# A change to a kernel

A Trainium2 kernel in raw Bass. Each change is traced through the code before it is run; then its result is given, and at the end why.

## The inputs

From the reference program:

~~~python
D_MODEL = 1024
BATCH = 1
SEQ = 512
DEPTH = 1
CHUNK = 64
EPS = 1e-6
D_RNN = 1024
RNN_BLOCKS = 8
RNN_BW = D_RNN // RNN_BLOCKS
CONV_W = 4
RG_C = 8.0
GLA_HEADS = 4
GLA_DK = 128
GLA_DV = 256
GLA_RANK = 16
GLA_TAU = 16.0
N_EXPERTS = 128
TOP_K = 8
D_EXPERT = 256
D_SHARED = 256
ROUTED_SCALE = 2.5
MOE_BLOCK = 64
IN_SPLITS = (D_RNN, D_RNN, GLA_HEADS * GLA_DK, GLA_HEADS * GLA_DK, GLA_HEADS * GLA_DV, GLA_HEADS * GLA_DV, GLA_RANK, D_MODEL, D_MODEL)
N_IN = 2 * D_RNN + 2 * GLA_HEADS * GLA_DK + 2 * GLA_HEADS * GLA_DV + GLA_RANK + 2 * D_MODEL
kernel_name = 'hybrid_rglru_gla_moe_adaln_encoder'
_drawn_inputs = setup_inputs
def setup_inputs(seed: int = 0) -> dict:
    key = jax.random.key(seed)
    ks = jax.random.split(key, 32)
    L, D = DEPTH, D_MODEL
    def nrm(k, shape, scale):
        return jax.random.normal(k, shape, jnp.float32) * scale
    def gain(k, shape):
        return 1.0 + 0.02 * jax.random.normal(k, shape, jnp.float32)
    a_pow = jax.random.uniform(ks[12], (L, D_RNN), jnp.float32, minval=0.9, maxval=0.999)
    a0 = a_pow ** (1.0 / RG_C)
    rg_lambda = jnp.log(a0) - jnp.log1p(-a0)
    return {
        'x': nrm(ks[0], (BATCH, SEQ, D), 1.0),
        'c': nrm(ks[1], (BATCH, D), 1.0),
        'ada_w': nrm(ks[2], (L, D, 6 * D), 0.5 * D ** -0.5),
        'ada_b': nrm(ks[3], (L, 6 * D), 0.02),
        'norm1_g': gain(ks[4], (L, D)),
        'w_in': nrm(ks[5], (L, D, N_IN), D ** -0.5),
        'conv_w': nrm(ks[6], (L, CONV_W, D_RNN), CONV_W ** -0.5),
        'conv_b': nrm(ks[7], (L, D_RNN), 0.02),
        'rg_wa': nrm(ks[8], (L, RNN_BLOCKS, RNN_BW, RNN_BW), RNN_BW ** -0.5),
        'rg_ba': nrm(ks[9], (L, D_RNN), 0.02),
        'rg_wx': nrm(ks[10], (L, RNN_BLOCKS, RNN_BW, RNN_BW), RNN_BW ** -0.5),
        'rg_bx': nrm(ks[11], (L, D_RNN), 0.02),
        'rg_lambda': rg_lambda,
        'gla_w_up': nrm(ks[13], (L, GLA_RANK, GLA_HEADS * GLA_DK), GLA_RANK ** -0.5),
        'gla_b_up': nrm(ks[14], (L, GLA_HEADS * GLA_DK), 0.02),
        'gla_norm_g': gain(ks[15], (L, GLA_HEADS, GLA_DV)),
        'w_branch_a': nrm(ks[16], (L, D_RNN, D), D_RNN ** -0.5),
        'w_branch_b': nrm(ks[17], (L, GLA_HEADS * GLA_DV, D), (GLA_HEADS * GLA_DV) ** -0.5),
        'w_out': nrm(ks[18], (L, D, D), D ** -0.5),
        'norm2_g': gain(ks[19], (L, D)),
        'router_w': nrm(ks[20], (L, D, N_EXPERTS), D ** -0.5),
        'router_b': nrm(ks[21], (L, N_EXPERTS), 0.01),
        'exp_w_gu': nrm(ks[22], (L, N_EXPERTS, D, 2 * D_EXPERT), D ** -0.5),
        'exp_w_down': nrm(ks[23], (L, N_EXPERTS, D_EXPERT, D), D_EXPERT ** -0.5),
        'shared_w_gu': nrm(ks[24], (L, D, 2 * D_SHARED), D ** -0.5),
        'shared_w_down': nrm(ks[25], (L, D_SHARED, D), D_SHARED ** -0.5),
        'final_g': gain(ks[26], (D,)),
    }
def setup_inputs(seed=0):
    import zlib
    import numpy as np
    out = dict(_drawn_inputs(seed))
    spreads = {}
    factors = {'norm1_g': 3.348,
     'rg_ba': 49.061,
     'rg_bx': 37.958,
     'gla_b_up': 7.915,
     'gla_norm_g': 22.325,
     'final_g': 7.63,
     'conv_b': 4.903,
     'norm2_g': 6.638,
     'router_b': 4.176}
    for name, (base, spread) in spreads.items():
        noise = np.random.default_rng([zlib.crc32(name.encode()), seed]).standard_normal(out[name].shape)
        drawn = base * np.exp(spread * noise) if base else spread * noise
        out[name] = __import__('jax').numpy.asarray(drawn.astype(out[name].dtype))
    for name, factor in factors.items():
        out[name] = (out[name] * factor).astype(out[name].dtype)
    return out
~~~

## The kernel

This version passes the check below. Parts that the changes do not touch are left out, as marked.

~~~python
from contextlib import ExitStack
import concourse.bass as bass
from concourse import mybir
ALU = mybir.AluOpType
ACT = mybir.ActivationFunctionType
F32 = mybir.dt.float32
BF16 = mybir.dt.bfloat16
U32 = mybir.dt.uint32
AX_X = mybir.AxisListType.X
P = 128
T = 512
TT = T // P
D = 1024
KT = D // P
NC = 512
CHUNK = 64
NCHUNK = T // CHUNK
HEADS = 4
DK = 128
DV = 256
RANK = 16
RNN_BLOCKS = 8
CONV_W = 4
RG_C = 8.0
EPS = 1e-6
E = 128
TOP_K = 8
DE = 256
MOE_BLOCKS = (T * TOP_K - E) // P + E
UNROLL, SPAN = 3, 6
SPANS = -(-MOE_BLOCKS // (UNROLL * SPAN))
TABLE = SPANS * SPAN * UNROLL + UNROLL
ROUTED_SCALE = 2.5
BANKS = 8
W_RX, W_RG, W_Q, W_K, W_V, W_OG, W_LR, W_GA, W_GB = 0, 1024, 2048, 2560, 3072, 4096, 5120, 5136, 6160
# ... lines 36 to 70 left out
def layer_program(nc, x, c, ada_w, ada_b, norm1_g, w_in, conv_w, conv_b, rg_wa, rg_ba, rg_wx, rg_bx,
# ... lines 72 to 74 left out
    J = {name: n for n, (name, _) in enumerate(jobs)}
    emptied_by = [engine for _, engine in jobs]
    emptied_n = [emptied_by[:n + 1].count(emptied_by[n]) for n in range(len(jobs))]
    with ExitStack() as ctx:
        def sb(name, shape, dt=F32, where=ctx):
            return where.enter_context(nc.sbuf_tensor(name, shape, dt))
        def sem(name):
            return ctx.enter_context(nc.semaphore(name))
        psum = ctx.enter_context(nc.psum_tensor("psum", [P, BANKS, NC], F32))
        u2_dram = nc.dram_tensor("u2_rows", (T, D), F32, kind="Internal").ap()
        sum_dram = nc.dram_tensor("expert_sum", (T + P, D), F32, kind="Internal").ap()
# ... lines 86 to 129 left out
        CW, CB, BA, BX, LAM, GN = 0, 32, 40, 48, 56, 64
        mix.close()
        moe = ExitStack()
        w_gu = sb("w_gu", [P, UNROLL, KT, 2 * DE], F32, moe)
        w_dn = sb("w_dn", [P, UNROLL, 2, D], F32, moe)
        u2T = sb("u2T", [P, KT, T], F32, moe)
        xg = sb("xg", [P, UNROLL, D], F32, moe)
        xT = sb("xT", [P, KT, P], F32, moe)
        y_rows = sb("y_rows", [P, D], F32, moe)
        router = sb("router", [P, KT, E], F32, moe)
# ... lines 140 to 156 left out
        got = sb("got", [P, 8], F32, moe)
        row_idx = sb("row_idx", [P, UNROLL, 1], U32, moe)
        order_of = mods[0:1, 4, 0:TABLE].bitcast(U32)
        fresh_of = mods[0:1, 5, 0:TABLE].bitcast(U32)
        add_idx = sb("add_idx", [P, UNROLL, 1], U32, moe)
        live_count = sb("live_count", [1, 1], U32, moe)
        row_w = sb("row_w", [P, UNROLL], F32, moe)
        gate_h = sel[:, 0:2].rearrange("p a n -> p (a n)")
        h_tok = sel[:, 2:4].rearrange("p a n -> p (a n)")
        hT = mask[:, 0:2]
        live_row = xT[0:1, 0:2].rearrange("p a n -> p (a n)")[:, 0:TABLE]
        expert_row = xT[0:1, 2:4].rearrange("p a n -> p (a n)")
        fresh_row = xT[0:1, 4:6].rearrange("p a n -> p (a n)")
        sgate = xT[:, 0:2].rearrange("p a n -> p (a n)")
        sum_tok = u2T[:, :, :].rearrange("p (t a) n -> p t (a n)", a=2)
        moe.close()
# ... lines 173 to 218 left out
        xg_zero = sem("xg_zero")
        w_loaded = [sem(f"w_loaded{s}") for s in range(UNROLL)]
        pick_ready = sem("pick_ready")
        idx_psum = sem("idx_psum")
        idx_ready = sem("idx_ready")
        gathered = [sem(f"gathered{s}") for s in range(UNROLL)]
        xT_psum = sem("xT_psum")
        xT_ready = sem("xT_ready")
        gu_done = sem("gu_done")
        silu_done = sem("silu_done")
        h_ready = sem("h_ready")
        hT_psum = sem("hT_psum")
        hT_ready = sem("hT_ready")
# ... lines 232 to 243 left out
        def bank(name):
            return psum[:, J[name] % BANKS, :]
        def wait_job(eng, name):
            eng.wait_ge(job_done, J[name] + 1)
        def wait_emptied(eng, name):
            n = J[name]
            eng.wait_ge(act_emptied if emptied_by[n] == "act" else dve_emptied, emptied_n[n])
        class Own:
            def __init__(self, eng, s):
                self.eng, self.s, self.n = eng, s, 0
            def __call__(self, ins):
                self.n += 1
                ins.then_inc(self.s, 1)
            def settle(self):
                self.eng.wait_ge(self.s, self.n)
        wl = w_in[0]
        k_major = lambda w: w.rearrange("(k p) n -> p k n", p=P)
        chunks = [(("ada", i), k_major(ada_w[0])[:, :, i * NC:(i + 1) * NC], ("ada", i)) for i in range(4)]
        chunks += [(("v", n), k_major(wl)[:, :, W_V + n * NC:W_V + (n + 1) * NC], ("v", n, TT - 1)) for n in range(2)]
        chunks += [("k", k_major(wl)[:, :, W_K:W_K + NC], ("k", TT - 1)),
                   ("q", k_major(wl)[:, :, W_Q:W_Q + NC], ("q", HEADS - 1))]
        for name, col in (("rg", W_RG), ("og", W_OG)):
            chunks += [((name, n), k_major(wl)[:, :, col + n * NC:col + (n + 1) * NC], (name, 4 * n + 3)) for n in range(2)]
        for n in range(2):
            chunks += [(("rx", n), k_major(wl)[:, :, W_RX + n * NC:W_RX + (n + 1) * NC], ("rx", 4 * n + 3))]
            chunks += [(("ada", i), k_major(ada_w[0])[:, :, i * NC:(i + 1) * NC], ("ada", i)) for i in range(4 + 4 * n, 8 + 4 * n)]
        for gate, y, col, w in (("gb", "yb", W_GB, w_branch_b), ("ga", "ya", W_GA, w_branch_a)):
            for n in range(2):
                chunks += [((gate, n), k_major(wl)[:, :, col + n * NC:col + (n + 1) * NC], (gate, 4 * n + 3)),
                           ((y, n), k_major(w[0])[:, :, n * NC:(n + 1) * NC], (y, 4 * n + 3))]
        chunks += [(("out", n), k_major(w_out[0])[:, :, n * NC:(n + 1) * NC], ("out", n, TT - 1)) for n in range(2)]
        chunks += [("sgu", k_major(shared_w_gu[0]), ("sgu", TT - 1))]
        chunks += [("sdown", shared_w_down[0].rearrange("(j p) n -> p j n", p=P), ("sdown", 1, TT - 1))]
        C = {name: n for n, (name, _, _) in enumerate(chunks)}
        def chunk(name):
            return ring[:, C[name] % 2]
        def wait_chunk(eng, name):
            eng.wait_ge(chunk_in[C[name] % 2], 16 * (C[name] // 2 + 1))
        sdown_w = ring[:, C["sdown"] % 2, 0:4].rearrange("p (j a) n -> p j (a n)", j=2)
        sh_tok = ring[:, C["sdown"] % 2, 4:6].rearrange("p a (t n) -> p (a t) n", n=DE)
        shT = ring[:, C["sdown"] % 2, 6:8]
        expert_gu = exp_w_gu[0].rearrange("e (p k) f -> e p k f", k=KT)
        expert_dn = exp_w_down[0].rearrange("e (j p) n -> e p j n", p=P)
        x_rows = x[0].rearrange("(t p) d -> p t d", p=P)
        SMALL = 7
        GU, HT, IDX, Y0 = 2, 3, 4, 5
        moe_bank = lambda n: psum[:, n, :]
        def live_blocks(eng, ask=True):
            with eng.Fori(0, SPANS) as span:
                live_span = eng.value_load(live_of[0:1, bass.ds(span * (SPAN * UNROLL), 1)], min_val=0, max_val=1)
                with eng.If(live_span > 0):
                    with eng.Fori(0, SPAN) as group:
                        i = span * SPAN + group
                        for s in range(UNROLL):
                            b = i * UNROLL + s
                            if not ask:
                                yield i, s, b
                                continue
                            live = eng.value_load(live_of[0:1, bass.ds(b, 1)], min_val=0, max_val=1)
                            with eng.If(live > 0):
                                yield i, s, b
                    eng.nop()
        block = ctx.enter_context(nc.Block())
        @block.sync
        def _(sp):
            for n, (name, src, _) in enumerate(chunks):
                if n >= 2:
                    wait_job(sp, chunks[n - 2][2])
                dst = sdown_w if name == "sdown" else ring[:, n % 2]
                sp.dma_start(dst, src).then_inc(chunk_in[n % 2], 16)
            wait_job(sp, ("out", 1, TT - 1))
            wait_emptied(sp, ("out", 1, TT - 1))
            sp.wait_ge(tables_ready, 1)
            def load_expert(b, s, done=None):
                live = sp.value_load(live_of[0:1, bass.ds(b, 1)], min_val=0, max_val=1)
                with sp.If(live > 0):
                    e = sp.value_load(expert_of[0:1, bass.ds(b, 1)], min_val=0, max_val=E - 1)
                    if done is not None:
                        sp.wait_ge(y_psum, done)
                    fresh = sp.value_load(fresh_of[0:1, bass.ds(b, 1)], min_val=0, max_val=1)
                    order = sp.value_load(order_of[0:1, bass.ds(b, 1)], min_val=0, max_val=E)
                    place = order % UNROLL
                    sp.dma_start(w_gu[:, bass.ds(place, 1)].rearrange("p o k f -> p (o k) f"), expert_gu[bass.ds(e, 1)].rearrange("o p k f -> p (o k) f"),
                                 cond=fresh > 0, bounds_check="skip_entire_dma").then_inc(w_loaded[s], 16)
                    sp.dma_start(w_dn[:, bass.ds(place, 1)].rearrange("p o j n -> p (o j) n"), expert_dn[bass.ds(e, 1)].rearrange("o p j n -> p (o j) n"),
                                 cond=fresh > 0, bounds_check="skip_entire_dma").then_inc(w_loaded[s], 16)
            for b in range(UNROLL):
                load_expert(b, b)
            for i, s, b in live_blocks(sp, ask=False):
                load_expert(b + UNROLL, s, 2 * b + 4)
            sp.wait_ge(experts_done, 1)
            sp.dma_start(sum_tok, sum_dram[0:T].rearrange("(t p) d -> p t d", p=P)).then_inc(sum_in, 16)
# ... lines 336 to 340 left out
        def _(pool):
            count = Own(pool, pool_own)
            def own(ins):
                count(ins)
                count.settle()
# ... lines 346 to 379 left out
            def step(n):
                if not isinstance(n, int) or n > 0:
                    pool.wait_ge(step_done, n)
                pool.tensor_tensor(step_word[:], ones[0:1, 0:1], ones[0:1, 0:1], ALU.mult).then_inc(step_done, 1)
            def gather(b, s, n):
                pool.wait_ge(idx_ready, b + 1)
                step(n)
                pool.indirect_dma_start(xg[:, s], None, u2_dram, bass.IndirectOffsetOnAxis(row_idx[:, s], 0),
                                        bounds_check=T - 1, oob_is_err=False).then_inc(gathered[s], 16)
            gather(0, 0, 0)
            gather(1, 1, 1)
            for i, s, b in live_blocks(pool):
                pool.wait_ge(xT_psum, 2 * b + 2)
                gather(b + 2, (s + 2) % UNROLL, 2 * b + 2)
                pool.wait_ge(scattered, 16 * b + 16)
                pool.wait_ge(y_ready, 2 * b + 4)
# ... lines 396 to 404 left out
        def _(act):
# ... lines 406 to 420 left out
            act.wait_ge(small_in, 16 * SMALL)
            act.activation(c_col[:], c_col[:], ACT.Silu).then_inc(c_ready, 1)
            act.wait_ge(x_in, 16)
            for t in range(TT):
# ... lines 425 to 479 left out
            for j in range(KT):
# ... lines 481 to 483 left out
                if j < 4:
                    wait_job(act, ("ss", HEADS - 1))
                act.activation(tmpT[:, j % 4], bank(("og", j)), ACT.Silu).then_inc(act_emptied, 1)
            for n in range(2):
                for q in range(4):
# ... lines 489 to 515 left out
            act.wait_ge(h_res, TT)
            act.dma_start(router[:], k_major(router_w[0])).then_inc(router_in, 16)
            act.dma_start(bias_row[:], router_b.broadcast_to([P, E])).then_inc(router_in, 16)
            for t in range(TT):
                act.wait_ge(h_res, TT + t + 1)
                act.activation(xT[:].rearrange("p k n -> p (k n)"), x_tok[:, t], ACT.Square, accum_out=stat[:, 4 + t:5 + t]).then_inc(sums2, 1)
                act.wait_ge(sums2, t + 1)
                act.activation(rstd[:, 4 + t:5 + t], stat[:, 4 + t:5 + t], ACT.Sqrt, bias=eps[:], scale=1.0 / D).then_inc(roots2, 1)
            for t in range(TT):
                act.wait_ge(u2_ready, t + 1)
                act.dma_start(u2_dram.rearrange("(t p) d -> p t d", p=P)[:, t], tmp_tok[:, t % 2]).then_inc(u2_out[t % 2], 16)
                for g in range(2):
                    wait_job(act, ("u2T", t, g))
                    act.activation(u2T[:, 4 * g:4 * g + 4, t * P:(t + 1) * P], bank(("u2T", t, g)).rearrange("p (k n) -> p k n", k=4), ACT.Copy).then_inc(act_emptied, 1)
            for t in range(TT):
                wait_job(act, ("router", t))
                act.activation(scores[:, t], bank(("router", t))[:, 0:E], ACT.Sigmoid).then_inc(act_emptied, 1)
            act.dma_start(row_a[:], final_g.rearrange("(o d) -> o d", o=1).broadcast_to([P, D])).then_inc(fg_in, 16)
            for t in range(TT):
                wait_job(act, ("sgu", t))
                if t:
                    wait_emptied(act, ("sgu", t - 1))
                act.activation(sgate, bank(("sgu", t))[:, 0:DE], ACT.Silu).then_inc(sgate_ready, 1)
            for t in range(TT):
                wait_job(act, ("shT", t))
                act.activation(shT[:, :, t * P:(t + 1) * P], bank(("shT", t))[:, 0:2 * P].rearrange("p (j n) -> p j n", j=2), ACT.Copy).then_inc(act_emptied, 1)
            for n in range(2):
                for t in range(TT):
                    wait_job(act, ("sdown", n, t))
                    act.activation(sum_tok[:, t, n * NC:(n + 1) * NC], bank(("sdown", n, t)), ACT.Copy).then_inc(act_emptied, 1)
            wait_emptied(act, ("sdown", 1, TT - 1))
            act.dma_start(sum_dram[0:T].rearrange("(t p) d -> p t d", p=P), sum_tok).then_inc(sum_started, 16)
            def turned_rows(n):
                for g in range(2):
                    act.wait_ge(xT_psum, 2 * n + 1 + g)
                    act.activation(xT[:, 4 * g:4 * g + 4], moe_bank(g).rearrange("p (k n) -> p k n", k=4), ACT.Copy).then_inc(xT_ready, 1)
            turned_rows(0)
            act.wait_ge(tables_ready, 1)
            act.nop().then_inc(y_ready, 2)
            for i, s, b in live_blocks(act):
                act.wait_ge(gu_done, b + 1)
                act.wait_ge(h_ready, b + 1)
                act.activation(gate_h, moe_bank(GU)[:, 0:DE], ACT.Silu).then_inc(silu_done, 1)
                turned_rows(b + 1)
                act.wait_ge(idx_ready, b + 1)
                act.wait_ge(scattered, 16 * b + 16)
                for g in range(2):
                    act.wait_ge(y_psum, 2 * b + 3 + g)
                    act.activation(y_rows[:, g * NC:(g + 1) * NC], moe_bank(Y0 + g), ACT.Copy, scale=row_w[:, s:s + 1]).then_inc(y_ready, 1)
            for t in range(TT):
                act.wait_ge(h2_res, t + 1)
                act.activation(xT[:].rearrange("p k n -> p (k n)"), x_tok[:, t], ACT.Square, accum_out=stat[:, t:t + 1]).then_inc(sums3, 1)
                act.wait_ge(sums3, t + 1)
                act.activation(rstd[:, t:t + 1], stat[:, t:t + 1], ACT.Sqrt, bias=eps[:], scale=1.0 / D).then_inc(roots3, 1)
        @block.vector
        def _(dve):
            own = Own(dve, dve_own)
            tt, ts, stt = dve.tensor_tensor, dve.tensor_scalar, dve.scalar_tensor_tensor
            wait_job(dve, "vectors")
            dve.tensor_copy(vec[:], bank("vectors")[:, 0:72]).then_inc(dve_emptied, 1)
            dve.wait_ge(small_in, 16 * SMALL)
            for n in range(4):
                wait_job(dve, ("ada", n))
                tt(sh1sc1[:, n], bank(("ada", n)), sh1sc1[:, n], ALU.add).then_inc(dve_emptied, 1)
            wait_emptied(dve, ("ada", 3))
            own(stt(row_a[:], sh1sc1[:, 2:4].rearrange("p a n -> p (a n)"), 1.0, row_a[:], ALU.add, ALU.mult))
            dve.wait_ge(roots1, 1)
            own(dve.reciprocal(rstd[:, 0:TT], rstd[:, 0:TT]))
            own.settle()
            for t in range(TT):
                if t >= 2:
                    wait_job(dve, ("uT", t - 2, 1))
                own(stt(tmp_tok[:, t % 2], x_tok[:, t], rstd[:, t:t + 1], row_a[:], ALU.mult, ALU.mult))
                own.settle()
                tt(tmp_tok[:, t % 2], tmp_tok[:, t % 2], sh1sc1[:, 0:2].rearrange("p a n -> p (a n)"), ALU.add).then_inc(u_ready, 1)
            dve.wait_ge(u_ready, TT)
            for t in range(TT):
                wait_job(dve, ("gate", t))
                dve.tensor_copy(la[:, t], bank(("gate", t))).then_inc(dve_emptied, 1)
            for t in range(TT):
                dve.wait_ge(log_ready, t + 1)
                stt(la[:, t], la[:, t], 0.0, er[:, t], ALU.min, ALU.subtract).then_inc(la_ready, 1)
            dve.wait_ge(sp_ready, 1)
# ... lines 599 to 601 left out
            for t in range(TT):
                wait_job(dve, ("k", t))
                wait_emptied(dve, ("rem", t))
                tt(er[:, t], bank(("k", t)), er[:, t], ALU.mult).then_inc(dve_emptied, 1)
            wait_emptied(dve, "tot")
            for n in range(NCHUNK):
# ... lines 608 to 622 left out
            for j in range(KT):
# ... lines 624 to 631 left out
                wait_emptied(dve, ("og", j))
                tt(oT[:, j], oT[:, j], tmpT[:, j % 4], ALU.mult).then_inc(og_used, 1)
            for n in range(2):
                for q in range(4):
# ... lines 636 to 646 left out
                for q in range(4):
                    j = 4 * n + q
                    wait_emptied(dve, ("ri", j))
                    tt(xr[:, q], xr[:, q], tmpT[:, q], ALU.mult).then_inc(ri_ready, 1)
                dve.wait_ge(ri_ready, 4 * n + 4)
                for q in range(4):
# ... lines 653 to 662 left out
                    own.settle()
                    own(tt(xr[:, q], xr[:, q], t2, ALU.mult))
                    own.settle()
                    own(dve.tensor_tensor_scan(t2, tau[:, q], xr[:, q], 0.0, ALU.mult, ALU.add))
                    own.settle()
                    tt(hgT[:, j], hgT[:, j], t2, ALU.mult).then_inc(rg_done, 1)
                for i in range(4 + 4 * n, 8 + 4 * n):
                    wait_job(dve, ("ada", i))
                    tt(mods[:, i - 4], bank(("ada", i)), mods[:, i - 4], ALU.add).then_inc(dve_emptied, 1)
            for j in range(KT):
                wait_emptied(dve, ("gb", j))
                wait_job(dve, ("yb", j))
                tt(mT[:, j], bank(("yb", j)), tmpT[:, j % 4], ALU.mult).then_inc(dve_emptied, 1)
            for j in range(KT):
                wait_emptied(dve, ("ga", j))
                wait_job(dve, ("ya", j))
                if j:
                    dve.wait_ge(m_ready, j)
                tt(t1, bank(("ya", j)), tmpT[:, j % 4], ALU.mult).then_inc(dve_emptied, 1)
                wait_emptied(dve, ("ya", j))
                tt(mT[:, j], mT[:, j], t1, ALU.add).then_inc(m_ready, 1)
            for n in range(2):
                for t in range(TT):
                    wait_job(dve, ("out", n, t))
                    if n or t:
                        dve.wait_ge(h_res, TT * n + t)
                    tt(t1, bank(("out", n, t)), mods[:, n], ALU.mult).then_inc(dve_emptied, 1)
                    wait_emptied(dve, ("out", n, t))
                    tt(x_tok[:, t, n * NC:(n + 1) * NC], x_tok[:, t, n * NC:(n + 1) * NC], t1, ALU.add).then_inc(h_res, 1)
            dve.wait_ge(n2_in, 16)
            own(stt(row_a[:], mods[:, 4:6].rearrange("p a n -> p (a n)"), 1.0, row_a[:], ALU.add, ALU.mult))
            own.settle()
            for t in range(TT):
# ... lines 696 to 702 left out
                own.settle()
                tt(tmp_tok[:, t % 2], tmp_tok[:, t % 2], mods[:, 2:4].rearrange("p a n -> p (a n)"), ALU.add).then_inc(u2_ready, 1)
            dve.wait_ge(router_in, 32)
            for t in range(TT):
                wait_emptied(dve, ("router", t))
                own(tt(sel[:, t], scores[:, t], bias_row[:], ALU.add))
                own.settle()
                own(dve.max(top8[:, t], sel[:, t]))
                own.settle()
                own(dve.match_replace(slot[:, t], top8[:, t], sel[:, t], -3e38))
                own.settle()
                own(tt(mask[:, t], slot[:, t], sel[:, t], ALU.not_equal))
                own.settle()
                dve.tensor_copy(mask_b[:, t], mask[:, t]).then_inc(mask_ready, 1)
                own(tt(w_left[:, t], scores[:, t], mask[:, t], ALU.mult))
                own.settle()
                own(dve.tensor_reduce(got[:, t:t + 1], w_left[:, t], AX_X, ALU.add))
# ... lines 720 to 724 left out
            for i in range(3):
                own(dve.tensor_copy(w3[:, :, :, i], w_left[:]))
                own.settle()
                if i < 2:
                    own(tt(w_left[:], w_left[:], w3[:, :, :, i], ALU.subtract))
                    own.settle()
            for t in range(TT):
                wait_job(dve, ("sgu", t))
                dve.wait_ge(sgate_ready, t + 1)
                tt(sh_tok[:, t], sgate, bank(("sgu", t))[:, DE:2 * DE], ALU.mult).then_inc(dve_emptied, 1)
            wait_job(dve, "count")
            dve.tensor_copy(n_col[:, 0:1], bank("count")[:, 0:1]).then_inc(dve_emptied, 1)
# ... lines 737 to 744 left out
            wait_job(dve, "bstart_col")
            tt(n_col[:, 3:4], bank("bstart_col")[:, 0:1], n_col[:, 1:2], ALU.add).then_inc(dve_emptied, 1)
            wait_emptied(dve, "bstart_col")
            own(ts(n_col[:, 3:4], n_col[:, 3:4], float(P), None, ALU.mult))
# ... lines 749 to 753 left out
            for t in range(TT):
                own(tt(slot[:, t], slot[:, t], sel[:, 0], ALU.add))
            own.settle()
            own(tt(slot[:], slot[:], mask[:], ALU.mult))
            own.settle()
            own(ts(slot[:], slot[:], -1.0, None, ALU.add))
# ... lines 760 to 762 left out
            own(dve.tensor_reduce(n_col[0:1, 2:3], live_row, AX_X, ALU.add))
            own.settle()
            own(dve.tensor_copy(live_count[:], n_col[0:1, 2:3]))
            own(ts(live_of[0:1, :], bank("table")[0:1, 0:TABLE], float(E), None, ALU.is_lt))
            ts(expert_row[:, 0:TABLE], bank("table")[0:1, 0:TABLE], float(E - 1), None, ALU.min).then_inc(dve_emptied, 1)
            wait_emptied(dve, "table")
            own(dve.tensor_copy(expert_of, expert_row[:, 0:TABLE]))
            own(dve.memset(fresh_row[:, 0:1], 1.0))
            own(tt(fresh_row[:, 1:TABLE], expert_row[:, 1:TABLE], expert_row[:, 0:TABLE - 1], ALU.not_equal))
            own.settle()
            own(dve.tensor_copy(fresh_of, fresh_row[:, 0:TABLE]))
            own(dve.tensor_tensor_scan(live_row, fresh_row[:, 0:TABLE], fresh_row[:, 0:TABLE], -1.0, ALU.add, ALU.bypass))
            own.settle()
            own(dve.tensor_copy(order_of, live_row))
            dve.wait_ge(xg_zero, 2)
            own(dve.tensor_copy(pick_cols[:, :, 0:2], tok_cols[:]))
            own.settle()
            dve.nop().then_inc(tables_ready, 1)
            def pick_rows(n):
                e = dve.value_load(expert_of[0:1, bass.ds(n, 1)], min_val=0, max_val=E - 1)
                if not isinstance(n, int) or n:
                    dve.wait_ge(idx_psum, n)
                for t in range(TT):
                    own_loop = ts(pick[:, t], iota_row[:], block_start[:, bass.ds(n, 1)], slot[:, t, bass.ds(e, 1)], ALU.add, ALU.is_equal)
                    own_loop.then_inc(pick_ready, 1)
                dve.tensor_copy(pick_cols[:, :, 2:5], w3[:, :, bass.ds(e, 1), :].rearrange("p t o w -> p t (o w)")).then_inc(pick_ready, 1)
            def find_rows(n, s):
                dve.wait_ge(idx_psum, n + 1)
                dve.tensor_copy(got[:, 0:5], moe_bank(IDX)[:, 0:5]).then_inc(found, 1)
                dve.wait_ge(found, 4 * n + 1)
                stt(got[:, 5:6], got[:, 0:1], -1.0, got[:, 1:2], ALU.add, ALU.add).then_inc(found, 1)
                dve.wait_ge(found, 4 * n + 2)
                stt(got[:, 6:7], got[:, 5:6], 0.0, dummy_row[:], ALU.is_lt, ALU.mult).then_inc(found, 1)
                stt(row_w[:, s:s + 1], got[:, 2:3], got[:, 3:4], got[:, 4:5], ALU.add, ALU.add).then_inc(found, 1)
                dve.wait_ge(found, 4 * n + 4)
                tt(row_idx[:, s], got[:, 5:6], got[:, 6:7], ALU.add).then_inc(idx_ready, 1)
            dve.nop().then_inc(h_ready, 1)
            for n in range(2):
                pick_rows(n)
                find_rows(n, n)
            for i, s, b in live_blocks(dve):
                dve.wait_ge(silu_done, b + 1)
                dve.wait_ge(hT_psum, b + 1)
                tt(h_tok, gate_h, moe_bank(GU)[:, DE:2 * DE], ALU.mult).then_inc(h_ready, 1)
                pick_rows(b + 2)
                dve.wait_ge(hT_psum, b + 2)
                dve.wait_ge(y_psum, 2 * b + 2)
                dve.tensor_copy(hT, moe_bank(HT)[:, 0:2 * P].rearrange("p (j n) -> p j n", j=2)).then_inc(hT_ready, 1)
                dve.wait_ge(y_ready, 2 * b + 2)
                dve.tensor_copy(add_idx[:, s], row_idx[:, s]).then_inc(add_ready, 1)
                find_rows(b + 2, (s + 2) % UNROLL)
            dve.wait_ge(sum_in, 16)
            for t in range(TT):
                own2 = tt(sum_tok[:, t], sum_tok[:, t], g2_row, ALU.mult)
                own(own2)
                own.settle()
                tt(x_tok[:, t], x_tok[:, t], sum_tok[:, t], ALU.add).then_inc(h2_res, 1)
            dve.wait_ge(fg_in, 16)
            for t in range(TT):
                dve.wait_ge(roots3, t + 1)
                own(dve.reciprocal(rstd[:, t:t + 1], rstd[:, t:t + 1]))
                own.settle()
                stt(x_tok[:, t], x_tok[:, t], rstd[:, t:t + 1], row_a[:], ALU.mult, ALU.mult).then_inc(out_ready, 1)
        @block.tensor
        def _(pe):
            def start_job(name):
                n = J[name]
                if n >= BANKS:
                    wait_emptied(pe, jobs[n - BANKS][0])
            def end_job(ins):
                ins.then_inc(job_done, 1)
            def product(name, lhs, rhs, dst=None, tiles=KT):
                start_job(name)
                dst = bank(name) if dst is None else dst
                for k in range(tiles):
                    mm = pe.matmul(dst, lhs(k), rhs(k), start=(k == 0), stop=(k == tiles - 1))
                end_job(mm)
            def turn(name, src, tiles):
                start_job(name)
                for i, k in enumerate(tiles):
                    mm = pe.transpose(bank(name)[:, i * P:(i + 1) * P], src(k), ident[:])
                end_job(mm)
            def feature_major(name, j, weights, acts):
                product(name, lambda k: weights[:, k, (j % 4) * P:(j % 4 + 1) * P], lambda k: acts[:, k])
            def token_major(name, t, weights, acts, tiles=KT):
                product(name, lambda k: acts[:, k, t * P:(t + 1) * P], lambda k: weights[:, k], tiles=tiles)
            pe.wait_ge(consts_ready, 1)
            pe.wait_ge(rows_in, 16 * 6)
            start_job("vectors")
            end_job(pe.transpose(bank("vectors")[:, 0:72], vec_rows, ident[0:72, 0:72]))
            pe.wait_ge(c_rep_ready, 1)
            def ada(i):
                wait_chunk(pe, ("ada", i))
                product(("ada", i), lambda k: c_rep[:, k], lambda k: chunk(("ada", i))[:, k])
# ... lines 857 to 865 left out
            for t in range(TT):
                product(("gate", t), lambda k: lrT[0:RANK + 1, t * P:(t + 1) * P], lambda k: wup[0:RANK + 1, :], tiles=1)
            for n in range(2):
                wait_chunk(pe, ("v", n))
                for t in range(TT):
                    token_major(("v", n, t), t, chunk(("v", n)), uT)
            for t in range(TT):
                pe.wait_ge(la_ready, t + 1)
                product(("rem", t), lambda k: later[:], lambda k: la[:, t], tiles=1)
            start_job("tot")
            for h in range(HEADS):
                for t in range(TT):
                    at = h * NCHUNK + 2 * t
                    mm = pe.matmul(bank("tot")[:, at:at + 2], la[:, t, h * DK:(h + 1) * DK], in_chunk[:], start=True, stop=True)
            end_job(mm)
            wait_chunk(pe, "k")
            for t in range(TT):
# ... lines 883 to 886 left out
            for n in range(NCHUNK + 1):
                if n < NCHUNK:
                    t, lo = n // 2, (n % 2) * CHUNK
                    wait_emptied(pe, ("k", t))
                    for g in range(2):
                        start_job(("kv", n, g))
                        for h in range(2 * g, 2 * g + 2):
                            mm = pe.matmul(bank(("kv", n, g))[:, (h % 2) * DV:(h % 2 + 1) * DV], er[lo:lo + CHUNK, t, h * DK:(h + 1) * DK],
                                           v_tok[lo:lo + CHUNK, t, h * DV:(h + 1) * DV], start=True, stop=True)
                        end_job(mm)
                if n >= 1:
                    m = n - 1
# ... lines 899 to 901 left out
                    for j in range(KT):
                        mm = pe.matmul(bank(("o", m))[:, j * CHUNK:(j + 1) * CHUNK], state[:, m % 2, j // 2, (j % 2) * P:(j % 2 + 1) * P],
                                       qT[:, j // 2, m * CHUNK:(m + 1) * CHUNK], start=True, stop=True)
                    end_job(mm)
            for j in range(KT):
                if j % 4 == 0:
                    wait_chunk(pe, ("rg", j // 4))
                feature_major(("rg", j), j, chunk(("rg", j // 4)), uT)
            for h in range(HEADS):
                pe.wait_ge(sq_ready, h + 1)
                product(("ss", h), lambda k: ones[:], lambda k: tmpT[:, 2 * (h % 2) + k], tiles=2)
            for j in range(KT):
                if j % 4 == 0:
# ... lines 915 to 917 left out
            for n in range(2):
# ... lines 919 to 921 left out
                for j in range(4 * n, 4 * n + 4):
                    wait_emptied(pe, ("rx", j))
                    for i, name in enumerate(("ra", "ri")):
                        product((name, j), lambda k: gate_w[:, i, j], lambda k: xr[:, j % 4], tiles=1)
                for i in range(4 + 4 * n, 8 + 4 * n):
                    ada(i)
# ... lines 928 to 942 left out
                for t in range(TT):
                    token_major(("out", n, t), t, chunk(("out", n)), mT)
            for t in range(TT):
                pe.wait_ge(u2_ready, t + 1)
                for g in range(2):
                    turn(("u2T", t, g), lambda k: tmp_tok[:, t % 2, k * P:(k + 1) * P], range(4 * g, 4 * g + 4))
            pe.wait_ge(router_in, 32)
            for t in range(TT):
                wait_emptied(pe, ("u2T", t, 1))
                product(("router", t), lambda k: u2T[:, k, t * P:(t + 1) * P], lambda k: router[:, k], dst=bank(("router", t))[:, 0:E])
            wait_chunk(pe, "sgu")
            for t in range(TT):
                token_major(("sgu", t), t, chunk("sgu"), u2T)
            pe.wait_ge(mask_ready, TT)
            product("count", lambda t: mask_b[:, t], lambda t: ones_b[:, 0:1], dst=bank("count")[:, 0:1], tiles=TT)
            start_job("pos")
            for t in range(TT):
                for i in range(t + 1):
                    mm = pe.matmul(bank("pos")[:, t * E:(t + 1) * E], tri[:] if i == t else ones_b[:], mask_b[:, i], start=(i == 0), stop=(i == t))
            end_job(mm)
            pe.wait_ge(nb_ready, 1)
            product("bstart_col", lambda k: tri[:], lambda k: nb_rep[:, 0:1], dst=bank("bstart_col")[:, 0:1], tiles=1)
            product("bstart_row", lambda k: nb_rep[:], lambda k: tri[:], dst=bank("bstart_row")[:, 0:E], tiles=1)
            pe.wait_ge(over_ready, 1)
            product("table", lambda k: ones_b[:, 0:1], lambda k: over[:], dst=bank("table")[0:1, 0:TABLE], tiles=1)
            for t in range(TT):
                wait_emptied(pe, ("sgu", t))
                turn(("shT", t), lambda k: sh_tok[:, t, k * P:(k + 1) * P], range(2))
            wait_chunk(pe, "sdown")
            wait_emptied(pe, ("shT", TT - 1))
            for n in range(2):
                for t in range(TT):
                    product(("sdown", n, t), lambda k: shT[:, k, t * P:(t + 1) * P], lambda k: sdown_w[:, k, n * NC:(n + 1) * NC], tiles=2)
            def find(n):
                pe.wait_ge(pick_ready, 5 * n + 5)
                if not isinstance(n, int) or n:
                    pe.wait_ge(idx_ready, n)
                for t in range(TT):
                    mm = pe.matmul(moe_bank(IDX)[:, 0:5], pick[:, t], pick_cols[:, t], start=(t == 0), stop=(t == TT - 1))
                mm.then_inc(idx_psum, 1)
            def turn_rows(n, s, uses):
                pe.wait_ge(gathered[s], uses)
                for k in range(KT):
                    mm = pe.transpose(moe_bank(k // 4)[:, (k % 4) * P:(k % 4 + 1) * P], xg[:, s, bass.ds(k, P, KT)], ident[:])
                    if k % 4 == 3:
                        mm.then_inc(xT_psum, 1)
            pe.wait_ge(act_emptied, emptied_by.count("act"))
            pe.wait_ge(dve_emptied, emptied_by.count("dve"))
            pe.wait_ge(tables_ready, 1)
            pe.nop().then_inc(hT_psum, 1)
            pe.nop().then_inc(y_psum, 2)
            find(0)
            find(1)
            turn_rows(0, 0, 16)
            for i, s, b in live_blocks(pe):
                order = pe.value_load(order_of[0:1, bass.ds(b, 1)], min_val=0, max_val=E)
                place = bass.ds(order % UNROLL, 1)
                pe.wait_ge(w_loaded[s], 32 * i + 32)
                pe.wait_ge(xT_ready, 2 * b + 2)
                for k in range(KT):
                    mm = pe.matmul(moe_bank(GU), xT[:, k], w_gu[:, place, k].rearrange("p o n -> p (o n)"), start=(k == 0), stop=(k == KT - 1))
                mm.then_inc(gu_done, 1)
                turn_rows(b + 1, (s + 1) % UNROLL, 16 * i + 16 + 16 * ((s + 1) // UNROLL))
                pe.wait_ge(h_ready, b + 2)
                for j in range(2):
                    mm = pe.transpose(moe_bank(HT)[:, j * P:(j + 1) * P], h_tok[:, j * P:(j + 1) * P], ident[:])
                mm.then_inc(hT_psum, 1)
                find(b + 2)
                pe.wait_ge(hT_ready, b + 1)
                pe.wait_ge(y_ready, 2 * b + 2)
                for g in range(2):
                    for j in range(2):
                        mm = pe.matmul(moe_bank(Y0 + g), hT[:, j], w_dn[:, place, j, g * NC:(g + 1) * NC].rearrange("p o n -> p (o n)"), start=(j == 0), stop=(j == 1))
                    mm.then_inc(y_psum, 1)
_INS = ["x", "c", "ada_w", "ada_b", "norm1_g", "w_in", "conv_w", "conv_b", "rg_wa", "rg_ba", "rg_wx", "rg_bx",
        "rg_lambda", "gla_w_up", "gla_b_up", "gla_norm_g", "w_branch_a", "w_branch_b", "w_out", "norm2_g",
        "router_w", "router_b", "exp_w_gu", "exp_w_down", "shared_w_gu", "shared_w_down", "final_g"]
def kernel(**inputs):
    import numpy as _np
    import concourse.bacc as _bacc
    from concourse import mybir as _mybir
    from concourse.bass_utils import run_bass_kernel_spmd as _run
    nc = _bacc.Bacc("TRN2", target_bir_lowering=False, num_devices=1)
    arrays, args = {}, []
    for name in _INS:
        a = _np.ascontiguousarray(inputs[name])
        arrays[f"in_{name}"] = a
        args.append(nc.dram_tensor(f"in_{name}", a.shape, _mybir.dt.from_np(a.dtype), kind="ExternalInput").ap())
    result = nc.dram_tensor("result", (1, T, D), _mybir.dt.float32, kind="ExternalOutput").ap()
    layer_program(nc, *args, result)
    r = _run(nc, [arrays], core_ids=[0])
    return r.results[0]["result"]
~~~

## The check

Each version is built for the chip and then run in the instruction-level simulator with its race detector on. The run must end, and the outputs must be finite and agree with the reference within bounds. A version can fail by a data race, a semaphore race, a deadlock, NaN or inf, wrong values, a read of memory that it has not written, or a refusal by the build. The simulator fills memory that was never written with NaN and refuses most reads of bytes that still belong to an earlier tile. The race detector takes semaphore waits and drains, with what follows from them, as order. Queue order serves between TensorE's matmuls and transposes, except in the row-tile case below; on another engine it does not order a compute instruction's write after an earlier compute instruction's read, whatever the distance. It also counts as data races, when nothing orders them, two engines on one PSUM bank and 32-partition quadrant, reads included; two matmuls from different row tiles of one tiling mode into one bank and quadrant; and two Pool instructions in which different Q7 cores both read or both write the same 16 partitions, the cores being counted from each operand's start partition. A wait on an engine's compute instruction covers its earlier compute instructions. Most reads of SBUF or PSUM bytes last written under another tensor's name are refused, padding included.

## Change 1, to the kernel above

~~~diff
--- before.py
+++ after.py
@@ -286,7 +286,7 @@
         expert_dn = exp_w_down[0].rearrange("e (j p) n -> e p j n", p=P)
         x_rows = x[0].rearrange("(t p) d -> p t d", p=P)
         SMALL = 7
-        GU, HT, IDX, Y0 = 2, 3, 4, 5
+        GATE, HT, IDX, Y0, UP = 2, 3, 4, 5, 7
         moe_bank = lambda n: psum[:, n, :]
         def live_blocks(eng, ask=True):
             with eng.Fori(0, SPANS) as span:
@@ -553,9 +553,9 @@
             act.wait_ge(tables_ready, 1)
             act.nop().then_inc(y_ready, 2)
             for i, s, b in live_blocks(act):
-                act.wait_ge(gu_done, b + 1)
+                act.wait_ge(gu_done, 2 * b + 1)
                 act.wait_ge(h_ready, b + 1)
-                act.activation(gate_h, moe_bank(GU)[:, 0:DE], ACT.Silu).then_inc(silu_done, 1)
+                act.activation(gate_h, moe_bank(GATE)[:, 0:DE], ACT.Silu).then_inc(silu_done, 1)
                 turned_rows(b + 1)
                 act.wait_ge(idx_ready, b + 1)
                 act.wait_ge(scattered, 16 * b + 16)
@@ -800,17 +800,19 @@
             for n in range(2):
                 pick_rows(n)
                 find_rows(n, n)
+            pick_rows(2)
             for i, s, b in live_blocks(dve):
                 dve.wait_ge(silu_done, b + 1)
+                dve.wait_ge(gu_done, 2 * b + 2)
                 dve.wait_ge(hT_psum, b + 1)
-                tt(h_tok, gate_h, moe_bank(GU)[:, DE:2 * DE], ALU.mult).then_inc(h_ready, 1)
-                pick_rows(b + 2)
+                tt(h_tok, gate_h, moe_bank(UP)[:, 0:DE], ALU.mult).then_inc(h_ready, 1)
                 dve.wait_ge(hT_psum, b + 2)
                 dve.wait_ge(y_psum, 2 * b + 2)
                 dve.tensor_copy(hT, moe_bank(HT)[:, 0:2 * P].rearrange("p (j n) -> p j n", j=2)).then_inc(hT_ready, 1)
                 dve.wait_ge(y_ready, 2 * b + 2)
                 dve.tensor_copy(add_idx[:, s], row_idx[:, s]).then_inc(add_ready, 1)
                 find_rows(b + 2, (s + 2) % UNROLL)
+                pick_rows(b + 3)
             dve.wait_ge(sum_in, 16)
             for t in range(TT):
                 own2 = tt(sum_tok[:, t], sum_tok[:, t], g2_row, ALU.mult)
@@ -980,9 +982,9 @@
                 for t in range(TT):
                     mm = pe.matmul(moe_bank(IDX)[:, 0:5], pick[:, t], pick_cols[:, t], start=(t == 0), stop=(t == TT - 1))
                 mm.then_inc(idx_psum, 1)
-            def turn_rows(n, s, uses):
+            def turn_rows(n, s, uses, tiles=range(KT)):
                 pe.wait_ge(gathered[s], uses)
-                for k in range(KT):
+                for k in tiles:
                     mm = pe.transpose(moe_bank(k // 4)[:, (k % 4) * P:(k % 4 + 1) * P], xg[:, s, bass.ds(k, P, KT)], ident[:])
                     if k % 4 == 3:
                         mm.then_inc(xT_psum, 1)
@@ -999,14 +1001,18 @@
                 place = bass.ds(order % UNROLL, 1)
                 pe.wait_ge(w_loaded[s], 32 * i + 32)
                 pe.wait_ge(xT_ready, 2 * b + 2)
-                for k in range(KT):
-                    mm = pe.matmul(moe_bank(GU), xT[:, k], w_gu[:, place, k].rearrange("p o n -> p (o n)"), start=(k == 0), stop=(k == KT - 1))
-                mm.then_inc(gu_done, 1)
-                turn_rows(b + 1, (s + 1) % UNROLL, 16 * i + 16 + 16 * ((s + 1) // UNROLL))
+                for g, to in ((0, GATE), (1, UP)):
+                    for k in range(KT):
+                        mm = pe.matmul(moe_bank(to)[:, 0:DE], xT[:, k],
+                                       w_gu[:, place, k, g * DE:(g + 1) * DE].rearrange("p o n -> p (o n)"), start=(k == 0), stop=(k == KT - 1))
+                    mm.then_inc(gu_done, 1)
+                after = (s + 1) % UNROLL, 16 * i + 16 + 16 * ((s + 1) // UNROLL)
+                turn_rows(b + 1, *after, tiles=range(6))
                 pe.wait_ge(h_ready, b + 2)
                 for j in range(2):
                     mm = pe.transpose(moe_bank(HT)[:, j * P:(j + 1) * P], h_tok[:, j * P:(j + 1) * P], ident[:])
                 mm.then_inc(hT_psum, 1)
+                turn_rows(b + 1, *after, tiles=range(6, KT))
                 find(b + 2)
                 pe.wait_ge(hT_ready, b + 1)
                 pe.wait_ge(y_ready, 2 * b + 2)
~~~

### Trace

1. The diff, hunk by hunk.
- Hunk 1: `GU` becomes `GATE` (bank 2) and the new `UP` (bank 7). HT=3, IDX=4 and Y0=5,6 are unchanged.
- Hunk 2 (ACT): waits on `gu_done` at 2b+1 and runs Silu from bank 2.
- Hunk 3 (DVE): `pick_rows(2)` comes before the loop. A new wait `gu_done >= 2b+2` is added, and `h_tok` reads bank 7. `pick_rows(b+2)` in mid-trip becomes `pick_rows(b+3)` at the end of the trip. This touches `pick`, `pick_cols`, `pick_ready`, `idx_psum`, `expert_of`, `block_start`.
- Hunk 4 (PE): `turn_rows` takes `tiles`.
- Hunk 5 (PE): two matmul groups write banks 2 and 7, with two `gu_done` increments. `turn_rows(b+1)` splits into k=0..5 before the hT transposes and k=6,7 after them. This touches banks 0 and 1, `xT_psum`, `xg`, `gathered`, `xT`.

2. Is bank 7 free and fully written? The loop banks are 0, 1 (xT), 2, 3, 4, 5 and 6, so 7 is unclaimed. Before the loop PE passes `pe.wait_ge(act_emptied, ...)` and `pe.wait_ge(dve_emptied, ...)`, so earlier jobs have left it. The group opens with `start=(k == 0)` and writes columns 0:256, exactly the range DVE reads. Operands: `xT[:, k]` is [128,128], the weight slice is [128,256], and the output is 256 fp32 within one bank. Gate is weight columns 0:256 and up is 256:512, matching the old halves of `GU`. The DVE `tt` has one PSUM input.

3. `gu_done` counts. Trip b raises it to 2b+1 after GATE and to 2b+2 after UP. At b=0 ACT waits for 1 and DVE for 2; at b=5 they wait for 11 and 12. Both increments sit on PE matmuls, which the Trainium skill (PSUM — Partial Sum Buffer) says complete in program order, so each value has one source. Silu reads bank 2 while PE writes bank 7, which is a different bank.

4. Can trip b+1 overwrite banks 2 and 7 too early? `h_ready` starts at 1, and DVE's `tt` of trip b makes it b+2. In trip b PE passes `pe.wait_ge(h_ready, b + 2)`. That `tt` is the reader of bank 7, and it follows `silu_done >= b+1`, so the Silu read of bank 2 is covered too. Both reads precede the next groups.

5. Banks 0 and 1 under the split. k=0..3 fill bank 0 and k=3 increments `xT_psum` to 2b+3. k=4,5 write bank 1 with no increment. k=6,7 follow the hT transposes and k=7 gives 2b+4. At b=0, `turned_rows(1)` waits for 3 and then 4. The bank 1 copy therefore waits for k=7, which covers k=4,5. The bank 0 copy may overlap PE writes to banks 1 and 3 only. The previous copies out of banks 0 and 1 are covered by `pe.wait_ge(xT_ready, 2 * b + 2)` at the top of the trip. The hT transposes between the halves use bank 3, so bank 1 keeps its columns 0:256.

6. Is `xT` overwritten while the UP group still reads it? ACT's copy into `xT[:, 0:4]` waits for `xT_psum >= 2b+3`. That increment is on a transpose issued after the UP matmuls, and a wait on a PE matmul or transpose covers the earlier ones. The read is finished.

7. `xg` reuse. Pool waits `xT_psum >= 2b+2` before `gather(b+2)` into slot (s+2)%3. That slot last held rows b−1, whose k=7 transpose gave 2b, so the wait covers it. Both calls of `turn_rows` wait on the same `gathered` value: at b=0 slot 1 at 16, at b=2 slot 0 at 32, as before. The repeated wait adds nothing and is met by the same gather.

8. Does the later 2b+4 form a cycle? k=6,7 now need `h_ready >= b+2`. That needs `silu_done >= b+1` (issued on ACT before `turned_rows(b+1)`), `gu_done >= 2b+2`, and `hT_psum >= b+1` from trip b−1. None depends on 2b+4. ACT's y copies come after the bank 1 copy and need `y_psum` from the end of PE's trip, which is later than k=7. Pool's `gather(b+2)` needs only rows b turned, and PE needs that gather in trip b+1.

9. `pick` and `pick_cols[:, :, 2:5]` rewrites. `pick_rows(n)` opens with `dve.wait_ge(idx_psum, n)`, meaning `find(n-1)` has finished reading.
- Prologue: `pick_rows(2)` waits for 2, given by `find(1)` before PE's loop; `pick_ready` reaches 15, and `find(2)` in trip 0 waits for 5·2+5=15.
- Trip 0: `find_rows(2)` waits `idx_psum >= 3`, then `pick_rows(3)` waits 3 and brings `pick_ready` to 20. `find(3)` in trip 1 waits for 20.
- Trip b: `pick_rows(b+3)` gives 5b+20, and `find(b+3)` waits for 5(b+3)+5, which is the same value.
`pick_rows(n+1)` cannot start before `find(n)` ends, so no later increment can meet a wait early. After the last live trip L−1, `pick_rows(L+2)` needs `idx_psum >= L+2`, given by `find(L+1)` in that trip. Its five increments have no waiter, which blocks nothing.

10. Bank 4 and the DVE/PE order. `find(b+2)` waits `idx_ready >= b+2`, from `find_rows(b+1)` in trip b−1 (prologue for b=0). In trip b DVE waits `hT_psum >= b+2`, then copies hT; PE runs k=6,7 and `find(b+2)` without needing that copy, then waits `hT_ready >= b+1`. `find_rows(b+2)` then proceeds. No instruction waits on a later one.

11. Neighbours on DVE. `pick_rows` now follows the `row_idx` write. It writes `pick` and `pick_cols`, and reads `expert_of`, `iota_row`, `block_start`, `slot` and `w3`. None of these is `got`, `row_w` or `row_idx`. DVE never reads `pick`. The next trip's `tt` touches `h_tok`, `gate_h` and bank 7. The `idx_psum >= b+2` wait that left mid-trip guarded only the `pick` writes. `pick_rows(2)` reads tables finished under `own.settle()` before `tables_ready`.

12. Index b+3 against the table. MOE_BLOCKS = (4096−128)//128+128 = 159, SPANS = ceil(159/18) = 9, TABLE = 162+3 = 165. The loop's largest b is 161, and b+3 = 164, the last valid entry. `expert_of` is filled over 0:TABLE and clamped to E−1. The SP queue already reads it at `b + UNROLL`, but only when live; DVE's read is bounded by the same 164. A live b is at most 158, so n is at most 161 at run time. The allocation and fill of `block_start` are left out; the printed lines do not show its width.

13. Weighing. Every new PSUM access has a wait. The semaphore counts agree at b=0, in the middle and at the end, and no cycle appears. The riskiest new accesses are the early writes of `pick` in `pick_rows(b + 3)`, closed by `dve.wait_ge(idx_psum, n)`, and DVE's read of bank 7, closed by `dve.wait_ge(gu_done, 2 * b + 2)`. The residual risk is the unseen width of `block_start` at index b+3. The forecast is a pass.

Verdict before the run: it passes the check (chance of passing: 85 in 100).

### Result

The version passed the check.

## Why change 1 passed

A near version failed with a data race:

~~~text
PsumBankConflict: PSUM bank conflict (core 0): Activation READ(psum) and the earlier PE WRITE(psum) both use PSUM bank 2, partitions 0-31, and nothing orders them: the earlier instruction is PE instruction #1090 and engine Activation is only synchronized with PE instructions through #1082.
Prior Instruction I-4462 :  PE Matmult out=[dt.float32@psum_set+1280:[[4096, 128], [1, 256]]] in=[dt.float32@w_gu_set:R[PE_tmp_4460][[12288, 128], [1, 256]], dt.float32@xT_set+896:[[1024, 128], [1, 128]]] start_tensor_calc=False stop_tensor_calc=True tile_size=(128, 128) tile_position=(0, 0)  update:S[gu_done]++1
[cut]
~~~

From that version to this one (the hunks that bear on the fault; one other is left out):

~~~diff
--- before.py
+++ after.py
@@ -287,5 +287,5 @@
         x_rows = x[0].rearrange("(t p) d -> p t d", p=P)
         SMALL = 7
-        GU, HT, IDX, Y0 = 2, 3, 4, 5
+        GATE, HT, IDX, Y0, UP = 2, 3, 4, 5, 7
         moe_bank = lambda n: psum[:, n, :]
         def live_blocks(eng, ask=True):
@@ -556,5 +556,5 @@
                 act.wait_ge(gu_done, 2 * b + 1)
                 act.wait_ge(h_ready, b + 1)
-                act.activation(gate_h, moe_bank(GU)[:, 0:DE], ACT.Silu).then_inc(silu_done, 1)
+                act.activation(gate_h, moe_bank(GATE)[:, 0:DE], ACT.Silu).then_inc(silu_done, 1)
                 turned_rows(b + 1)
                 act.wait_ge(idx_ready, b + 1)
@@ -806,5 +806,5 @@
                 dve.wait_ge(gu_done, 2 * b + 2)
                 dve.wait_ge(hT_psum, b + 1)
-                tt(h_tok, gate_h, moe_bank(GU)[:, DE:2 * DE], ALU.mult).then_inc(h_ready, 1)
+                tt(h_tok, gate_h, moe_bank(UP)[:, 0:DE], ALU.mult).then_inc(h_ready, 1)
                 dve.wait_ge(hT_psum, b + 2)
                 dve.wait_ge(y_psum, 2 * b + 2)
@@ -1002,14 +1002,16 @@
                 pe.wait_ge(w_loaded[s], 32 * i + 32)
                 pe.wait_ge(xT_ready, 2 * b + 2)
-                for g in range(2):
+                for g, to in ((0, GATE), (1, UP)):
                     for k in range(KT):
-                        mm = pe.matmul(moe_bank(GU)[:, g * DE:(g + 1) * DE], xT[:, k],
+                        mm = pe.matmul(moe_bank(to)[:, 0:DE], xT[:, k],
                                        w_gu[:, place, k, g * DE:(g + 1) * DE].rearrange("p o n -> p (o n)"), start=(k == 0), stop=(k == KT - 1))
                     mm.then_inc(gu_done, 1)
-                turn_rows(b + 1, (s + 1) % UNROLL, 16 * i + 16 + 16 * ((s + 1) // UNROLL))
+                after = (s + 1) % UNROLL, 16 * i + 16 + 16 * ((s + 1) // UNROLL)
+                turn_rows(b + 1, *after, tiles=range(6))
                 pe.wait_ge(h_ready, b + 2)
                 for j in range(2):
                     mm = pe.transpose(moe_bank(HT)[:, j * P:(j + 1) * P], h_tok[:, j * P:(j + 1) * P], ident[:])
                 mm.then_inc(hT_psum, 1)
+                turn_rows(b + 1, *after, tiles=range(6, KT))
                 find(b + 2)
                 pe.wait_ge(hT_ready, b + 1)
~~~

The weakest place is the early Silu. Of this trip's matmuls ACT awaits only those under `act.wait_ge(gu_done, 2 * b + 1)`, the gate group (its `h_ready` wait is met by trip b−1), so it can read PSUM while PE still runs the eight matmuls of the up group. It holds because `for g, to in ((0, GATE), (1, UP))` sends the two groups to banks 2 and 7. Silu reads `moe_bank(GATE)`, and DVE reads `moe_bank(UP)` only after `gu_done >= 2b+2`.

The near version wrote both groups to `moe_bank(GU)[:, g * DE:(g + 1) * DE]` under the same wait. The message names an Activation read and a PE matmul on bank 2. The matmul has `stop_tensor_calc=True` and increments `gu_done`. Its offset is 1280 = 2·512 + 256, which is the up half. ACT is synchronized through #1082 and the write is #1090, eight later: the up group. The read is the Silu of columns 0:256, the only ACT instruction of the loop that reads bank 2.

The rule comes from the message and from the Trainium skill (PSUM — Partial Sum Buffer), which agree: two engines on one bank and quadrant collide even at disjoint columns. The original kernel also used bank 2 for both halves, but its single `gu_done` increment followed all its matmuls. A chip run of this version: not run.

The trace in hindsight. Step 3 decided it: "Silu reads bank 2 while PE writes bank 7, which is a different bank", with step 2 showing bank 7 free. The near version's conflict is exactly that overlap. Two steps say "only" wrongly, without harm to their conclusions. Step 5 says that the bank 0 copy may overlap PE writes to "banks 1 and 3 only", but neither `find(b + 2)` on bank 4 nor the y matmuls on banks 5 and 6 wait for that copy; the next write to bank 0 does, through `xT_ready`. Step 8 says that `gather(b+2)` "needs only rows b turned", but it also waits for `idx_ready >= b+3`, which needs `find(b + 2)`, issued after k=6,7; PE needs that gather only in trip b+1, so there is still no cycle. Step 13 ranked the `pick` writes and DVE's read of bank 7 as riskiest; the near run points instead to the Silu read during the up group. Steps 11 and 12 rested on left-out lines, the fill and width of `block_start`. The pass settles step 12's doubt in the simulator for the indices these inputs reach; the build also accepted the index b+3.

To carry over. When a matmul group is split so that a reader starts after the first part's semaphore increment, check which PSUM bank the remaining part writes: disjoint columns of the reader's bank and quadrant still conflict, while a separate bank does not.
